# PEER routing: rescheduling the half-0 top-16 lists of heads 2 and 3 against the last query block's pieces and the first expert dot products

A Trainium2 kernel in raw Bass, reviewed for correctness before it was run.

## The reference

~~~python
import jax
import jax.numpy as jnp
from jax import lax
import numpy as np
D_MODEL = 2048
BATCH = 1
SEQ = 256
DEPTH = 1
HEAD_DIM = 128
ROPE_THETA = 10000.0
NORM_EPS = 1e-6
Q_BLOCK = 128
NEG_INF = -1e30
TINY = 1e-30
NSA_HEADS = 8
NSA_KV_GROUPS = 2
NSA_HPG = NSA_HEADS // NSA_KV_GROUPS
CMP_BLOCK = 32
CMP_STRIDE = 16
CMP_HIDDEN = 256
SEL_BLOCK = 64
SEL_TOPK = 16
SEL_Q_CHUNK = 32
FORCED_SCORE = 1e4
WINDOW = 512
FOX_HEADS = 8
PEER_HEADS = 8
PEER_N_KEYS = 128
PEER_N_EXPERTS = PEER_N_KEYS * PEER_N_KEYS
PEER_KEY_DIM = 256
PEER_HALF = PEER_KEY_DIM // 2
PEER_TOPK = 16
PEER_TOKEN_CHUNK = 128
NSA_Q_W = NSA_HEADS * HEAD_DIM
NSA_KV_W = NSA_KV_GROUPS * HEAD_DIM
NSA_GATE_W = 3 * NSA_HEADS
FOX_W = FOX_HEADS * HEAD_DIM
IN_WIDTHS = (NSA_Q_W, NSA_KV_W, NSA_KV_W, NSA_KV_W, NSA_KV_W, NSA_KV_W, NSA_KV_W, NSA_GATE_W, FOX_W, FOX_W, FOX_W, FOX_HEADS, D_MODEL, D_MODEL)
IN_TOTAL = sum(IN_WIDTHS)
kernel_name = 'nsa_fox_peer_hybrid_block'
def rms_norm(x, g):
    xf = x.astype(jnp.float32)
    y = xf * lax.rsqrt(jnp.mean(xf * xf, axis=-1, keepdims=True) + NORM_EPS)
    return (y * g.astype(jnp.float32)).astype(x.dtype)
def rope_cos_sin(pos):
    inv_freq = ROPE_THETA ** (-jnp.arange(0, HEAD_DIM, 2, dtype=jnp.float32) / HEAD_DIM)
    ang = pos.astype(jnp.float32)[:, None] * inv_freq[None, :]
    return jnp.cos(ang), jnp.sin(ang)
def apply_rope(x, cos, sin):
    half = HEAD_DIM // 2
    xf = x.astype(jnp.float32)
    x1, x2 = xf[..., :half], xf[..., half:]
    c, s = cos[None, :, None, :], sin[None, :, None, :]
    return jnp.concatenate([x1 * c - x2 * s, x2 * c + x1 * s], axis=-1).astype(x.dtype)
def masked_softmax(s, mask):
    s = jnp.where(mask, s.astype(jnp.float32), NEG_INF)
    m = jnp.max(s, axis=-1, keepdims=True)
    e = jnp.where(mask, jnp.exp(s - m), 0.0)
    return e / jnp.maximum(jnp.sum(e, axis=-1, keepdims=True), TINY)
def compress(tok, pos_emb, w1, w2):
    B, S, G, D = tok.shape
    n_chunks = S // CMP_STRIDE
    ratio = CMP_BLOCK // CMP_STRIDE
    n_blk = n_chunks - ratio + 1
    chunks = tok.reshape(B, n_chunks, CMP_STRIDE, G, D)
    blocks = jnp.concatenate([chunks[:, m:m + n_blk] for m in range(ratio)], axis=2)
    blocks = blocks + pos_emb[None, None, :, None, :]
    flat = blocks.transpose(0, 1, 3, 2, 4).reshape(B, n_blk, G, CMP_BLOCK * D)
    return jax.nn.gelu(flat @ w1) @ w2
def nsa_compressed(q, kc, vc):
    S, Nc = q.shape[1], kc.shape[1]
    s = jnp.einsum('bsghd,bngd->bghsn', q, kc) * (HEAD_DIM ** -0.5)
    t = jnp.arange(S)
    end = jnp.arange(Nc) * CMP_STRIDE + CMP_BLOCK - 1
    p = masked_softmax(s, end[None, :] <= t[:, None])
    o = jnp.einsum('bghsn,bngd->bsghd', p.astype(vc.dtype), vc)
    return o, p
def select_blocks(p_cmp):
    S, Nc = p_cmp.shape[3], p_cmp.shape[4]
    Ns = S // SEL_BLOCK
    c_start = np.arange(Nc) * CMP_STRIDE
    s_start = np.arange(Ns) * SEL_BLOCK
    overlap = (c_start[:, None] < s_start[None, :] + SEL_BLOCK) & (s_start[None, :] < c_start[:, None] + CMP_BLOCK)
    imp = jnp.einsum('bghsn,nj->bgsj', p_cmp, jnp.asarray(overlap, jnp.float32))
    t = jnp.arange(S)
    cur = t // SEL_BLOCK
    j = jnp.arange(Ns)
    forced = (j[None, :] == 0) | (j[None, :] == cur[:, None]) | (j[None, :] == cur[:, None] - 1)
    future = j[None, :] * SEL_BLOCK > t[:, None]
    score = jnp.where(forced, FORCED_SCORE, imp)
    score = jnp.where(future, NEG_INF, score)
    _, idx = lax.top_k(score, min(SEL_TOPK, Ns))
    return idx
def nsa_selected(q, k, v, idx):
    B, S, G, Hg, D = q.shape
    Ns = S // SEL_BLOCK
    n = idx.shape[-1]
    kb = k.reshape(B, Ns, SEL_BLOCK, G, D).transpose(0, 3, 1, 2, 4)
    vb = v.reshape(B, Ns, SEL_BLOCK, G, D).transpose(0, 3, 1, 2, 4)
    C = SEL_Q_CHUNK
    nC = S // C
    qc = q.reshape(B, nC, C, G, Hg, D).transpose(1, 0, 2, 3, 4, 5)
    ic = idx.reshape(B, G, nC, C, n).transpose(2, 0, 1, 3, 4)
    gather = jax.vmap(jax.vmap(lambda tab, ix: tab[ix]))
    scale = HEAD_DIM ** -0.5
    def chunk(args):
        qi, ii, c0 = args
        kg = gather(kb, ii)
        vg = gather(vb, ii)
        s = jnp.einsum('bcghd,bgcnkd->bghcnk', qi, kg) * scale
        tq = c0 + jnp.arange(C)
        kpos = ii[..., None] * SEL_BLOCK + jnp.arange(SEL_BLOCK)
        mask = (kpos <= tq[None, None, :, None, None]).reshape(B, G, 1, C, n * SEL_BLOCK)
        p = masked_softmax(s.reshape(B, G, Hg, C, n * SEL_BLOCK), mask).reshape(B, G, Hg, C, n, SEL_BLOCK)
        return jnp.einsum('bghcnk,bgcnkd->bcghd', p.astype(vg.dtype), vg)
    o = lax.map(chunk, (qc, ic, jnp.arange(nC) * C))
    return o.transpose(1, 0, 2, 3, 4, 5).reshape(B, S, G, Hg, D)
def nsa_window(q, k, v):
    B, S, G, Hg, D = q.shape
    nQ = S // Q_BLOCK
    L = Q_BLOCK + WINDOW
    kp = jnp.pad(k, ((0, 0), (WINDOW, 0), (0, 0), (0, 0)))
    vp = jnp.pad(v, ((0, 0), (WINDOW, 0), (0, 0), (0, 0)))
    qb = q.reshape(B, nQ, Q_BLOCK, G, Hg, D).transpose(1, 0, 2, 3, 4, 5)
    scale = HEAD_DIM ** -0.5
    def blk(args):
        qi, i = args
        start = i * Q_BLOCK
        ki = lax.dynamic_slice_in_dim(kp, start, L, axis=1)
        vi = lax.dynamic_slice_in_dim(vp, start, L, axis=1)
        s = jnp.einsum('bqghd,bkgd->bghqk', qi, ki) * scale
        tq = start + jnp.arange(Q_BLOCK)
        spos = start - WINDOW + jnp.arange(L)
        diff = tq[:, None] - spos[None, :]
        mask = (spos[None, :] >= 0) & (diff >= 0) & (diff < WINDOW)
        p = masked_softmax(s, mask)
        return jnp.einsum('bghqk,bkgd->bqghd', p.astype(vi.dtype), vi)
    o = lax.map(blk, (qb, jnp.arange(nQ)))
    return o.transpose(1, 0, 2, 3, 4, 5).reshape(B, S, G, Hg, D)
def fox_attention(q, k, v, log_f):
    B, S, H, D = q.shape
    nQ = S // Q_BLOCK
    c = lax.cumsum(log_f, axis=1).transpose(0, 2, 1)
    qb = q.reshape(B, nQ, Q_BLOCK, H, D).transpose(1, 0, 2, 3, 4)
    cb = c.reshape(B, H, nQ, Q_BLOCK).transpose(2, 0, 1, 3)
    scale = D ** -0.5
    kpos = jnp.arange(S)
    def blk(args):
        qi, ci, i = args
        s = jnp.einsum('bqhd,bkhd->bhqk', qi, k).astype(jnp.float32) * scale + ci[..., None] - c[:, :, None, :]
        tq = i * Q_BLOCK + jnp.arange(Q_BLOCK)
        p = masked_softmax(s, kpos[None, :] <= tq[:, None])
        return jnp.einsum('bhqk,bkhd->bqhd', p.astype(v.dtype), v)
    o = lax.map(blk, (qb, cb, jnp.arange(nQ)))
    return o.transpose(1, 0, 2, 3, 4).reshape(B, S, H, D)
def peer(x, w_query, sub_keys_1, sub_keys_2, expert_down, expert_up):
    B, S, D = x.shape
    T = B * S
    xt = x.reshape(T, D)
    q = (xt @ w_query).reshape(T, PEER_HEADS, PEER_KEY_DIM)
    s1 = jnp.einsum('thd,hkd->thk', q[..., :PEER_HALF], sub_keys_1).astype(jnp.float32)
    s2 = jnp.einsum('thd,hkd->thk', q[..., PEER_HALF:], sub_keys_2).astype(jnp.float32)
    v1, i1 = lax.top_k(s1, PEER_TOPK)
    v2, i2 = lax.top_k(s2, PEER_TOPK)
    cand = (v1[..., :, None] + v2[..., None, :]).reshape(T, PEER_HEADS, PEER_TOPK * PEER_TOPK)
    cand_idx = (i1[..., :, None] * PEER_N_KEYS + i2[..., None, :]).reshape(T, PEER_HEADS, PEER_TOPK * PEER_TOPK)
    top_s, pos = lax.top_k(cand, PEER_TOPK)
    eidx = jnp.take_along_axis(cand_idx, pos, axis=-1)
    g = jax.nn.softmax(top_s, axis=-1)
    C = PEER_TOKEN_CHUNK
    nC = T // C
    HK = PEER_HEADS * PEER_TOPK
    def chunk(args):
        xi, ei, gi = args
        u = expert_down[ei]
        a = jax.nn.gelu(jnp.einsum('cd,ced->ce', xi, u)).astype(jnp.float32)
        w = (a * gi).astype(xi.dtype)
        return jnp.einsum('ce,ced->cd', w, expert_up[ei])
    out = lax.map(chunk, (xt.reshape(nC, C, D), eidx.reshape(nC, C, HK), g.reshape(nC, C, HK)))
    return out.reshape(B, S, D)
def setup_inputs(seed: int = 0) -> dict:
    key = jax.random.key(seed)
    ks = jax.random.split(key, 24)
    f32 = jnp.float32
    def nrm(k, shape, scale):
        return jax.random.normal(k, shape, f32) * scale
    return {
        'x': nrm(ks[0], (BATCH, SEQ, D_MODEL), 1.0),
        'norm_mix_gain': 1.0 + nrm(ks[1], (DEPTH, D_MODEL), 0.05),
        'w_in': nrm(ks[2], (DEPTH, D_MODEL, IN_TOTAL), D_MODEL ** -0.5),
        'nsa_gate_bias': nrm(ks[3], (DEPTH, NSA_GATE_W), 0.1),
        'fox_forget_bias': 3.0 + nrm(ks[4], (DEPTH, FOX_HEADS), 0.5),
        'merge_gate_bias': nrm(ks[5], (DEPTH, 2 * D_MODEL), 0.1),
        'k_cmp_pos': nrm(ks[6], (DEPTH, CMP_BLOCK, HEAD_DIM), 0.1),
        'k_cmp_w1': nrm(ks[7], (DEPTH, CMP_BLOCK * HEAD_DIM, CMP_HIDDEN), (CMP_BLOCK * HEAD_DIM) ** -0.5),
        'k_cmp_w2': nrm(ks[8], (DEPTH, CMP_HIDDEN, HEAD_DIM), CMP_HIDDEN ** -0.5),
        'v_cmp_pos': nrm(ks[9], (DEPTH, CMP_BLOCK, HEAD_DIM), 0.1),
        'v_cmp_w1': nrm(ks[10], (DEPTH, CMP_BLOCK * HEAD_DIM, CMP_HIDDEN), (CMP_BLOCK * HEAD_DIM) ** -0.5),
        'v_cmp_w2': nrm(ks[11], (DEPTH, CMP_HIDDEN, HEAD_DIM), CMP_HIDDEN ** -0.5),
        'w_up_nsa': nrm(ks[12], (DEPTH, NSA_Q_W, D_MODEL), NSA_Q_W ** -0.5),
        'w_up_fox': nrm(ks[13], (DEPTH, FOX_W, D_MODEL), FOX_W ** -0.5),
        'w_out': nrm(ks[14], (DEPTH, D_MODEL, D_MODEL), D_MODEL ** -0.5),
        'norm_ffn_gain': 1.0 + nrm(ks[15], (DEPTH, D_MODEL), 0.05),
        'peer_w_query': nrm(ks[16], (DEPTH, D_MODEL, PEER_HEADS * PEER_KEY_DIM), D_MODEL ** -0.5),
        'peer_sub_keys_1': nrm(ks[17], (DEPTH, PEER_HEADS, PEER_N_KEYS, PEER_HALF), PEER_HALF ** -0.5),
        'peer_sub_keys_2': nrm(ks[18], (DEPTH, PEER_HEADS, PEER_N_KEYS, PEER_HALF), PEER_HALF ** -0.5),
        'peer_expert_down': nrm(ks[19], (DEPTH, PEER_N_EXPERTS, D_MODEL), D_MODEL ** -0.5),
        'peer_expert_up': nrm(ks[20], (DEPTH, PEER_N_EXPERTS, D_MODEL), 0.5),
        'norm_final_gain': 1.0 + nrm(ks[21], (D_MODEL,), 0.05),
    }
def reference(x, norm_mix_gain, w_in, nsa_gate_bias, fox_forget_bias, merge_gate_bias, k_cmp_pos, k_cmp_w1, k_cmp_w2, v_cmp_pos, v_cmp_w1, v_cmp_w2, w_up_nsa, w_up_fox, w_out, norm_ffn_gain, peer_w_query, peer_sub_keys_1, peer_sub_keys_2, peer_expert_down, peer_expert_up, norm_final_gain):
    B, S, _ = x.shape
    cos_t, sin_t = rope_cos_sin(jnp.arange(S))
    n_cmp = S // CMP_STRIDE - CMP_BLOCK // CMP_STRIDE + 1
    cos_c, sin_c = rope_cos_sin(jnp.arange(n_cmp) * CMP_STRIDE + CMP_BLOCK - 1)
    split_at = np.cumsum(np.array(IN_WIDTHS))[:-1].tolist()
    def grp(a):
        return a.reshape(B, S, NSA_KV_GROUPS, HEAD_DIM)
    for l in range(DEPTH):
        h = rms_norm(x, norm_mix_gain[l])
        proj = jnp.einsum('bsd,de->bse', h, w_in[l])
        (q_n, k_c, v_c, k_s, v_s, k_w, v_w, g_n, q_f, k_f, v_f, f_f, g_a, g_b) = jnp.split(proj, split_at, axis=-1)
        q_n = apply_rope(q_n.reshape(B, S, NSA_HEADS, HEAD_DIM), cos_t, sin_t).reshape(B, S, NSA_KV_GROUPS, NSA_HPG, HEAD_DIM)
        kc = apply_rope(compress(grp(k_c), k_cmp_pos[l], k_cmp_w1[l], k_cmp_w2[l]), cos_c, sin_c)
        vc = compress(grp(v_c), v_cmp_pos[l], v_cmp_w1[l], v_cmp_w2[l])
        o_cmp, p_cmp = nsa_compressed(q_n, kc, vc)
        idx = select_blocks(p_cmp)
        o_sel = nsa_selected(q_n, apply_rope(grp(k_s), cos_t, sin_t), grp(v_s), idx)
        o_win = nsa_window(q_n, apply_rope(grp(k_w), cos_t, sin_t), grp(v_w))
        gates = jax.nn.sigmoid(g_n + nsa_gate_bias[l]).reshape(B, S, NSA_KV_GROUPS, NSA_HPG, 3)
        o_nsa = (gates[..., 0:1] * o_cmp + gates[..., 1:2] * o_sel + gates[..., 2:3] * o_win).reshape(B, S, NSA_Q_W)
        log_f = jax.nn.log_sigmoid((f_f + fox_forget_bias[l]).astype(jnp.float32))
        o_fox = fox_attention(q_f.reshape(B, S, FOX_HEADS, HEAD_DIM), k_f.reshape(B, S, FOX_HEADS, HEAD_DIM), v_f.reshape(B, S, FOX_HEADS, HEAD_DIM), log_f).reshape(B, S, FOX_W)
        merged = (jax.nn.sigmoid(g_a + merge_gate_bias[l, :D_MODEL]) * (o_nsa @ w_up_nsa[l])
                  + jax.nn.sigmoid(g_b + merge_gate_bias[l, D_MODEL:]) * (o_fox @ w_up_fox[l]))
        x = x + merged @ w_out[l]
        x = x + peer(rms_norm(x, norm_ffn_gain[l]), peer_w_query[l], peer_sub_keys_1[l], peer_sub_keys_2[l], peer_expert_down[l], peer_expert_up[l])
    return rms_norm(x, norm_final_gain)
_drawn_inputs = setup_inputs
def setup_inputs(seed=0):
    import zlib
    import numpy as np
    out = dict(_drawn_inputs(seed))
    spreads = {}
    factors = {'nsa_gate_bias': 2.92, 'k_cmp_pos': 4.273}
    for name, (base, spread) in spreads.items():
        noise = np.random.default_rng([zlib.crc32(name.encode()), seed]).standard_normal(out[name].shape)
        drawn = base * np.exp(spread * noise) if base else spread * noise
        out[name] = jnp.asarray(drawn.astype(out[name].dtype))
    for name, factor in factors.items():
        out[name] = (out[name] * factor).astype(out[name].dtype)
    return out
~~~

## The kernel before

This version passed the check below.

Parts that the change does not touch are left out, as marked.

~~~python
from contextlib import ExitStack
import numpy as np
import concourse.bass as bass
from concourse import mybir
F32 = mybir.dt.float32
F32R = mybir.dt.float32r
U32 = mybir.dt.uint32
I16 = mybir.dt.int16
ALU = mybir.AluOpType
ACT = mybir.ActivationFunctionType
AX_X = mybir.AxisListType.X
P = 128
SEQ = 256
D = 2048
HALVES = SEQ // P
HD = 128
ROT = HD // 2
KC = D // P
NSA_H, GROUPS, HPG = 8, 2, 4
FOX_H = 8
CMP_STRIDE, CMP_BLOCK, CMP_HID = 16, 32, 256
NCMP = SEQ // CMP_STRIDE - CMP_BLOCK // CMP_STRIDE + 1
CMP_ROWS = 32
SCALE = float(HD) ** -0.5
EPS = 1e-6
NEG = -1e30
TINY = 1e-30
GELU_C0, GELU_C1 = 0.7978845608028654, 0.044715
PEER_H, NKEYS, TOPK = 8, 128, 16
SLOTS = PEER_H * TOPK
LOWEST = -3.0e38
Q_N, KV_C, KV_S, KV_W, G_N = 0, 1024, 1536, 2048, 2560
Q_F, V_F, F_F, G_A = 2584, 4632, 5656, 5664
NGATE = 3 * NSA_H
CT = {}
def _columns():
    at = 0
    for name, n in (("ident", P), ("tri", P), ("mask", 384), ("cos", HALVES * ROT), ("sin", HALVES * ROT),
                    ("cosc", ROT), ("sinc", ROT), ("c01", HALVES * NCMP), ("cneg", HALVES * NCMP),
                    ("iota", TOPK), ("augsel", FOX_H), ("fold", CMP_ROWS)):
        CT[name] = (at, at + n)
        at += n
    return at
NCONST = _columns()
def const_table():
    t = np.zeros((P, NCONST + NKEYS), np.float32)
    t[:, NCONST:] = np.arange(NKEYS)
    def put(name, a):
        lo, hi = CT[name]
        t[:a.shape[0], lo:hi] = a.reshape(a.shape[0], -1)
    i = np.arange(P)
    put("ident", np.eye(P, dtype=np.float32))
    put("tri", (i[:, None] <= i[None, :]).astype(np.float32))
    causal = np.where(i[None, :] <= i[:, None], 0.0, NEG)
    put("mask", np.concatenate([causal, np.zeros((P, P)), causal], axis=1))
    freq = np.float32(10000.0) ** (-np.arange(0, HD, 2, dtype=np.float32) / np.float32(HD))
    ang = np.arange(SEQ, dtype=np.float32)[:, None] * freq[None, :]
    put("cos", np.cos(ang).reshape(HALVES, P, ROT).transpose(1, 0, 2))
    put("sin", np.sin(ang).reshape(HALVES, P, ROT).transpose(1, 0, 2))
    end = np.arange(NCMP) * CMP_STRIDE + CMP_BLOCK - 1
    angc = end.astype(np.float32)[:, None] * freq[None, :]
    put("cosc", np.cos(angc))
    put("sinc", np.sin(angc))
    seen = (end[None, None, :] <= (i[:, None, None] + P * np.arange(HALVES)[None, :, None]))
    put("c01", seen.astype(np.float32))
    put("cneg", np.where(seen, 0.0, NEG))
    put("iota", np.tile(np.arange(TOPK), (P, 1)))
    sel = np.zeros((2 * FOX_H, FOX_H))
    for h in range(FOX_H):
        sel[h, h] = sel[FOX_H + h, h] = 1.0
    put("augsel", sel)
    put("fold", np.tile(np.eye(CMP_ROWS), (P // CMP_ROWS, 1)))
    return t
PIECES = 4
KPP = 4
GATES0, UPS0, OUT0, QRY0, NBLK = 11, 19, 23, 27, 31
CMP_AFTER = 4
W_IN_COL = [Q_N, Q_N + 512, KV_C, KV_S, KV_W, Q_F, Q_F + 512, Q_F + 1024, Q_F + 1536, V_F, V_F + 512]
TRANSPOSED = {2, 5, 6, 7, 8}
UNITS = [("fox", h) for h in range(FOX_H)] + [(b, h) for h in range(NSA_H) for b in ("sel", "win")]
NU = len(UNITS)
NSETUP, NLATE = 6, 6
P_RING = 4
CMP_FOLD, CMP_HIDT, CMP_KVC, CMP_KCT = 1, 2, 3, 4
GS = 8
GPH = SLOTS // GS
RING = 8
LATE_H = 4
DENSE = (SLOTS, LATE_H * TOPK)
LATE = SLOTS - DENSE[1]
NG = (DENSE[0] + DENSE[1]) // GS
SPREAD_G = SLOTS // GS
NUM1_AT = 17
X0_AT = 51
X1_BLOCK, X1_DOT = 8, 138
W1_AT = 26
XRES_AT = 29
PE_SLOTS = tuple(range(9, 121, 3))
EARLY_AT = (114, 122, 130)
DIAG_BEHIND = 7
PE_RING = 4
ROUNDS = 4
WARM = 2
SCORES_1_AT = 45
NUM0_AT = 57
LISTS, SUMS, END = "lists", "sums", "end"
TOPK_AT = {(1, SUMS): 10, (1, END): 14}
TOPK_AT.update({u: 19 + 23 * j // 5 for j, u in enumerate(
    (k, *part) for k in range(2, 8) for part in ((LISTS, 0), (LISTS, 1), (SUMS,), (END,)))})
FIRST_DOTS = 9
SOFT_LAST_AT = 4
LATE_AT = (42, 50, 58, 66, 74, 82)
LATE_FREE = (0, 0, 0, 0, 16, 32)
LATE_A = 32
IDLE = 1
WHOLE = 8
POOL_FROM = 3
LATE_SKIPS = (104, 112, 120)
LATE_FIRST = 125
RESIDUAL_AT = NKEYS - 8
ROW_AT = 72
PRE = 1
QUARTER = D // 4
BT = 4
NB = P // BT
PAIRS = P // 2
QUADS = P // 4
QSLOTS = SLOTS // 4
LAST_SIX = 139
TOP_A, TOP_B = 4, 4
NCAND = TOP_A * TOPK + (TOPK - TOP_A) * TOP_B
NB1 = QUADS // BT
NBX = NB + NB1
def build(nc, x, norm_mix_gain, w_in, nsa_gate_bias, fox_forget_bias, merge_gate_bias, k_cmp_pos, k_cmp_w1,
          k_cmp_w2, v_cmp_pos, v_cmp_w1, v_cmp_w2, w_up_nsa, w_up_fox, w_out, norm_ffn_gain, peer_w_query,
          peer_sub_keys_1, peer_sub_keys_2, peer_expert_down, peer_expert_up, norm_final_gain, consts, out):
    with ExitStack() as ctx:
        def sem(name):
            return ctx.enter_context(nc.semaphore(name))
        base = -(-nc.sbuf_base // 512) * 512
        def at(name, shape, kb, dt=F32):
            n = int(np.prod(shape[1:])) * 4
            assert base + kb * 1024 + n <= nc.sbuf_usable_end, name
            return nc.alloc_sbuf_tensor_at(name, shape, dt, offset=int(base + kb * 1024))
        ct = at("ct", [P, NCONST], 0)
        cols = at("cols", [P, P], 4.5)
        rows = at("rows", [64, 2, P], 5)
        ones = at("ones", [P, P], 6)
        small = at("small", [P, 704], 6.5)
        keep = at("keep", [P, 192], 9.25)
        MERGE_B, MIX_G, FFN_G, KPOS, VPOS = 0, 32, 48, 64, 96
        cut = [0]
        def tile(*dims, dt=F32, parts=P):
            n = int(np.prod(dims))
            a = small[0:parts, cut[0]:cut[0] + n]
            cut[0] += n
            assert cut[0] <= 704
            if len(dims) > 1:
                names = "abcd"[:len(dims)]
                a = a.rearrange(f"p ({' '.join(names)}) -> p {' '.join(names)}", **dict(zip(names, dims)))
            return a if dt == F32 else a.bitcast(dt)
        def const(name, parts=P):
            lo, hi = CT[name]
            return ct[0:parts, lo:hi]
        ident = const("ident")
        act_both = at("act_both", [P, 2, KC, SEQ], 10, F32R)
        act_hi, act_lo = act_both[:, 0], act_both[:, 1]
        raw = at("raw", [P, PIECES, KPP, 512], 42)
        w_hi = at("w_hi", [P, 2, KPP, 512], 74, F32R)
        w_lo = at("w_lo", [P, 2, KPP, 512], 90, F32R)
        qkfT = at("qkfT", [P, 2 * FOX_H, SEQ], 106)
        vf = at("vf", [P, HALVES, 1024], 122)
        kvsw = at("kvsw", [P, HALVES, 2, 4, HD], 130)
        gateT = at("gateT", [P, 32, SEQ], 106)
        keysT = at("keysT", [P, 2 * PEER_H, NKEYS], 106)
        keys = at("keys", [P, 2, PEER_H, HD], 114)
        ffn_row = at("ffn_row", [P, D], 122)
# ... lines 178 to 205 left out
        DOWN_AT = [42 + 8 * r if r < 4 else 8 * r - 22 for r in range(RING)] + list(EARLY_AT)
# ... lines 207 to 245 left out
        U_AT = (154, 162, 194, 138)
# ... lines 247 to 296 left out
        psum = ctx.enter_context(nc.psum_tensor("psum", [P, 8, 512], F32))
# ... lines 298 to 376 left out
        ks_ps = sem("ks_ps")
        topk_read = sem("topk_read")
        soft_in = sem("soft_in")
        soft_exp = sem("soft_exp")
# ... lines 381 to 425 left out
        OUT_COLS = (slice(0, D // 2), slice(D // 2, D))
# ... lines 427 to 439 left out
        X_BANKS = ((2, 3, 4, 5), (2, 3, 4, 5, 6, 7))
        def x_bank(n0, k):
            return X_BANKS[n0 > 0][k % len(X_BANKS[n0 > 0])]
        SCORE_BANKS = ((2, 3, 6, 7), (4, 5, 6, 7))
# ... lines 444 to 476 left out
        LATE_OPS = 2 * LATE - PRE
# ... lines 478 to 480 left out
        def last_down(r):
            return max([d for d in range(len(down_slot)) if down_slot[d] == r and r < 4], default=NG * GS - 1)
        late_slot, late_turn, late_before = [], [], []
        last_op = {}
# ... lines 485 to 575 left out
        def _(pe):
# ... lines 577 to 604 left out
            def tr_piece(hi, lo, ahi, alo, k0, bank, nk):
                for k in range(KPP):
                    kk = k0 + k
                    for c in range(4):
                        o = psum[:, bank + c // 2, (c % 2) * SEQ:(c % 2 + 1) * SEQ]
                        cs = slice(c * P, (c + 1) * P)
                        first = kk == 0 and c % 2 == 0
                        mm(o, hi[:, k, cs], ahi[:, kk, :], start=first, stop=False)
                        mm(o, hi[:, k, cs], alo[:, kk, :], start=False, stop=False)
# ... lines 614 to 623 left out
            def weight_block(b, par, kind, before=None, behind=None):
                bank = 2 * par if kind in ("nat", "tr") else 4 * (1 - par)
                for p in range(PIECES):
                    if before:
                        before(p)
                    pe.wait_ge(lo_done, b * 4 + (p + 1))
                    if kind == "out" and p == PIECES - 1:
                        pe.wait_ge(mer_lo, 4)
                    hi, lo = w_hi[:, p % 2], w_lo[:, p % 2]
# ... lines 633 to 650 left out
            def after(b):
# ... lines 652 to 666 left out
                if b == 4:
# ... lines 668 to 674 left out
                    for kv in range(2):
                        for p in range(PIECES):
                            pe.wait_ge(cmp_loaded[PIECES * kv + p], 16)
                            w1 = cmp_w[PIECES * kv + p]
                            for r in range(8):
                                at_ = CMP_ROWS * (r % 4)
                                last = mm(psum[at_:at_ + CMP_ROWS, 6 + kv, 0:CMP_HID], flat[:, kv, 8 * p + r, :], w1[:, r, :],
                                          start=p == 0 and r < 4, stop=p == PIECES - 1 and r >= 4)
                            last.then_inc(cmp_used, 1)
                if b == 5:
# ... lines 685 to 747 left out
            def block_scores(p):
# ... lines 749 to 754 left out
                for h in range(NSA_H):
                    last = mm(psum[:, 7, (half * NSA_H + h) * 16:(half * NSA_H + h) * 16 + NCMP],
                              qnT[:, h, half * P:(half + 1) * P], kcT[:, h // HPG, :],
                              start=half == 0 and h == 0, stop=True)
                if half == 1:
                    last.then_inc(cs_ps, 1)
# ... lines 761 to 768 left out
            def score(u):
# ... lines 770 to 775 left out
                S = psum[:, u % 2, :]
# ... lines 777 to 800 left out
            def pv(u):
# ... lines 802 to 804 left out
                begins = kind != "win"
                if begins and hs >= 2:
                    pe.wait_ge(o_lo_done, hs - 1)
                if kind == "sel":
# ... lines 809 to 871 left out
                last.then_inc(ks_ps, 1)
            def first_queries():
                bank = 4 * (1 - QRY0 % 2)
                for p in range(PIECES):
                    head, k0 = p // 2, 8 * (p % 2)
                    if p == 0:
                        transpose_x(xn, KC, range(0, 8))
                    if p == 1:
                        transpose_x(xn, KC, range(12, 16))
                    pe.wait_ge(lo_done, QRY0 * 4 + p + 1)
                    hi, lo = by_head(w_hi[:, p % 2]), by_head(w_lo[:, p % 2])
                    for k in range(8):
                        kk = k0 + k
                        if p == 0 and k == 4:
                            transpose_x(xn, KC, range(8, 12))
                        if p < 2 and k % 4 == 0:
                            pe.wait_ge(act_lo_done, KC + kk + 4)
                        if p == 2 and k == 4:
                            pe.wait_ge(actA, QRY0 - 7)
                            head_scores(0)
                        for c in range(2):
                            o, cs = psum[:, bank + head, c * SEQ:(c + 1) * SEQ], slice(c * P, (c + 1) * P)
                            mm(o, hi[:, k, cs], act_hi[:, kk, :], start=kk == 0 and c == 0, stop=False)
                            mm(o, hi[:, k, cs], act_lo[:, kk, :], start=False, stop=False)
                            last = mm(o, lo[:, k, cs], act_hi[:, kk, :], start=False, stop=kk == KC - 1)
                    last.then_inc(piece_used, 1)
            def scores_behind(c):
                def behind(p):
                    if p == 0:
                        pe.wait_ge(actA, QRY0 + c - 8)
                        pe.wait_ge(dveA, QRY0 + c - 8)
                        if c == 1:
                            head_scores(1)
                        else:
                            key_scores(0, c - 1).then_inc(ks_ps, 1)
                return behind
            pe.wait_ge(dveA, QRY0 - 9)
            first_queries()
            for c in range(1, 4):
                pe.wait_ge(dveA, QRY0 + c - 9)
                if c >= 2:
                    pe.wait_ge(actA, QRY0 + c - 9)
                weight_block(QRY0 + c, (QRY0 + c) % 2, "qry", behind=scores_behind(c))
            pe.wait_ge(actA, NBLK - 8)
            pe.wait_ge(dveA, NBLK - 8)
            key_scores(0, 3).then_inc(ks_ps, 1)
            def key_scores_1():
                pe.wait_ge(topk_read, 4)
                for vh in range(PEER_H):
                    n_, t0 = (4, P + QUADS * (vh // 2)) if vh < 4 else (2, P + PAIRS)
                    h, nt = vh % 2 if vh < 4 else vh - 4, P // n_
                    for l in range(2):
                        col = 2 * vh + l
                        for g in range(n_):
                            j = 2 * (PEER_H // n_ * g + h) + l
                            last = mm(psum[g * nt:(g + 1) * nt, SCORE_BANKS[1][col // 4],
                                           (col % 4) * NKEYS:(col % 4 + 1) * NKEYS],
                                      qT[:, j, t0:t0 + nt], keysT[:, j, :], start=True, stop=True)
                last.then_inc(ks_ps, 1)
            def turn(src, k0, r):
                if r >= 2:
                    pe.wait_ge(rT_done, r - 1)
                for k in range(4):
                    ins = nc.tensor.transpose(psum[:, r % 2, k * P:(k + 1) * P], src[:, (k0 + k) * P:(k0 + k + 1) * P], ident)
                ins.then_inc(rT_ps, 1)
            def products(n_, q):
                r = round_of(n_, q)
                pe.wait_ge(rT_done, r + 1)
                if q == 0 and n_ >= 2:
                    pe.wait_ge(diag_done, n_ - 1)
                for k in range(4):
                    last = mm(psum[:, 2 + n_ % 2, 0:P], rT[:, r % ROUNDS, k, :], xT[:, 4 * q + k, :],
                              start=q == 0 and k == 0, stop=q == 3 and k == 3)
                last.then_inc(rT_used, 1)
                if q == 3:
                    pe.wait_ge(rT_used, 4 * n_ + 4)
                    pe.sem_inc(dot_ps, 1)
            def x_groups(o, part, n_, q):
                nt = P // n_
                for g in range(n_):
                    last = mm(o[g * nt:(g + 1) * nt, :], ident[:, part * nt:(part + 1) * nt],
                              xn[:, 1, 512 * q:512 * q + 512], start=True, stop=True)
                return last
            def x_sets(k):
                if k >= 2:
                    pe.wait_ge(x_out, k - 1)
                part, n_ = (1, 4) if k < 4 else (1, 2)
                x_groups(psum[:, 5 + k % 2, :], part, n_, k % 4).then_inc(sel_ps, 1)
            pe.wait_ge(normed, 8)
            for q in range(4):
                turn(xn[:, 0], 4 * q, q)
            for n_, t in enumerate(PE_SLOTS):
                if t == SCORES_1_AT:
                    key_scores_1()
                if t == X0_AT:
                    for q in range(4):
                        pe.wait_ge(rT_done, X0_ROUND + q - 1)
                        x_groups(psum[:, q % 2, :], 0, 4, q).then_inc(rT_ps, 1)
                pe.wait_ge(pe_in[n_ % PE_RING], 16 * (n_ // PE_RING + 1))
                r0 = round_of(n_, 0)
                turn(pe_rows[n_ % PE_RING], 0, r0)
                turn(pe_rows[n_ % PE_RING], 4, r0 + 1)
                products(n_, 0)
                turn(pe_rows[n_ % PE_RING], 8, r0 + 2)
                products(n_, 1)
                turn(pe_rows[n_ % PE_RING], 12, r0 + 3)
                products(n_, 2)
                products(n_, 3)
                for _ in range(WARM):
                    mm(psum[:, 0, 0:P], ident, ident, start=True, stop=True)
            def weights_T():
                pe.wait_ge(w_done, 1)
                nc.tensor.transpose(psum[:, 7, 0:P], gw[0].rearrange("p h s -> p (h s)"), ident).then_inc(w_ps, 1)
            def numbers_T():
                pe.wait_ge(num_done, 2)
                pe.wait_ge(topk_read, 5)
                for l in range(2):
                    ins = mm(psum[:, 4, l * QUADS:(l + 1) * QUADS], key_q[1][:, l].rearrange("p g s -> p (g s)"), sel_r[:],
                             start=True, stop=True)
                ins.then_inc(sel_ps, 1)
            def weights_T_quads(k):
                pe.wait_ge(w_done, k + 2)
                bank = (4, 1)[k]
                mm(psum[:, bank, P:P + QUADS], gw_q[:].rearrange("p g s -> p (g s)"), sel[:], start=True, stop=True).then_inc(w_ps, 1)
            def distances(b):
                if b >= 1:
                    pe.wait_ge(dist_done, b)
                for l in range(2):
                    o = psum[:, l, :]
                    if b < NB:
                        lists, pick = key_r[:, 1 - l, :], ident_r[:, BT * b:BT * b + BT]
                    else:
                        lists, pick = key_q[0][:, 1 - l].rearrange("p g s -> p (g s)"), sel_r[:, BT * (b - NB):BT * (b - NB) + BT]
                    mm(o, lists, pick.unsqueeze(2).to_broadcast([P, BT, NKEYS]), start=True, stop=False)
                    ins = mm(o, ident_r[:], iota_neg[:].unsqueeze(1).to_broadcast([P, BT, NKEYS]), start=False, stop=True)
                ins.then_inc(dist_ps, 1)
            def spread(b):
                pe.wait_ge(oh2_ready, b + 1)
                if b >= 2:
                    pe.wait_ge(W_out, b - 1)
                for q in range(BT):
# ... lines 1013 to 1031 left out
            distances(1)
            pe.wait_ge(topk_read, 5)
            weights_T()
            pe.wait_ge(diag_done, len(PE_SLOTS))
# ... lines 1036 to 1139 left out
        def _(pool):
# ... lines 1141 to 1195 left out
            for t in (*first, *range(len(first), NG * GS + PRE)):
                half, slot = t // SLOTS, t % SLOTS
                if t in (0, TOPK) or t and slot % (2 * TOPK) == 0:
                    pool.wait_ge(eidx_done, index_sets(t))
                if t in PE_SLOTS:
# ... lines 1201 to 1203 left out
                    elif n_ < 2:
                        pool.wait_ge(piece_used, 4 * NBLK - 1 + n_)
                    else:
                        pool.wait_ge(down_used, max(d for d in range(len(order)) if down_slot[d] == RING + 4 - n_) + 1)
# ... lines 1208 to 1213 left out
                elif r < 4:
                    pool.wait_ge(lo_done, 4 * (NBLK - 1) + r + 1)
                elif r in (4, 6):
                    pool.wait_ge(piece_used, 4 * (NBLK - 1) + 2)
                elif r < RING:
                    pool.wait_ge(piece_used, 4 * NBLK)
                else:
                    pool.wait_ge(normed, 8)
# ... lines 1222 to 1248 left out
        def _(act):
            A = nc.scalar.activation
# ... lines 1251 to 1273 left out
            def hi_piece(b, p):
                act.wait_ge(raw_loaded[p], uses(b) * 16)
                if not (isinstance(b, int) and b == 0 and p < 2):
                    act.wait_ge(piece_used, b * 4 + (p - 1))
                nc.scalar.copy(w_hi[:, p % 2], raw[:, p]).then_inc(hi_done, 1)
# ... lines 1279 to 1472 left out
            hi_piece(QRY0, 3)
            for b in range(QRY0 + 1, NBLK):
                hi_piece(b, 0)
                hi_piece(b, 1)
# ... lines 1477 to 1479 left out
                hi_piece(b, 3)
            evac(NBLK - 1)
            def soft_exp_of(i, half, h0, h1):
                act.wait_ge(soft_in, i)
# ... lines 1484 to 1555 left out
            def x_groups_out(q):
                act.wait_ge(rT_ps, X0_ROUND + q + 1)
                nc.scalar.copy(x_b[0][:, 512 * q:512 * q + 512], psum[:, q % 2, :]).then_inc(rT_done, 1)
            act.wait_ge(piece_used, 4 * NBLK)
            soft_pairs([0])
            for r in range(4):
                row_out(r)
            soft_at = {k: TOPK_AT[k, END] for k in range(1, 8)}
            for n_, t in enumerate(PE_SLOTS):
                for k in [k for k in soft_at if soft_at[k] < t]:
# ... lines 1566 to 1647 left out
        def _(dve):
            V = nc.vector
# ... lines 1650 to 1764 left out
            def flat_part(kv, m):
                if kv == 0 and m == 0:
                    dve.wait_ge(actA, 3)
                    dve.wait_ge(dveA, 3)
# ... lines 1769 to 1771 left out
                for g in range(GROUPS):
                    ins = tt(flat[:, kv, rs, g * NCMP:(g + 1) * NCMP], tok[:, :, g, m:m + NCMP],
                             cols[:, pc0:pc0 + CMP_STRIDE].unsqueeze(2).to_broadcast([P, CMP_STRIDE, NCMP]), ALU.add)
                if kv == 1 and m == 1:
                    ins.then_inc(flat_done, 1)
            for b in range(GATES0):
# ... lines 1778 to 1923 left out
            def top16(lists):
# ... lines 1925 to 1934 left out
                for src, scratch, v, ix in lists:
                    seq(V.max_index(ix[:, 8:16], v[:, 8:16], scratch))
            def top_lists(half, h):
                def scores(j):
                    return psum[:, SCORE_BANKS[half][j // 4], (j % 4) * NKEYS:(j % 4 + 1) * NKEYS]
                top16([(scores(2 * h + l), list2[:, 2 * (h % 2) + l, :], val[:, half, h, l, :], ind[:, half, h, l, :])
                       for l in range(2)])
                settle()
                if h % 2 == 1 and (half == 0 or h == PEER_H - 1):
                    V.sem_inc(topk_read, 1)
            def top_sums(half, h0, h1):
                nh, at_ = h1 - h0, slice(h0 % 2, h0 % 2 + h1 - h0)
# ... lines 1947 to 1956 left out
            def topk_end(half, h0, h1):
# ... lines 1958 to 1962 left out
                if h1 % 2 == 0:
                    ins.then_inc(soft_in, 1)
                if half == 1 and h0 == 0:
                    dve.wait_ge(numT_done, 1)
                at_ = pos[:, half, hs]
# ... lines 1968 to 2003 left out
                V.tensor_copy(eidx[:, half, ks], eidf[:, ks]).then_inc(eidx_done, 1)
                if h1 == PEER_H and half == 0:
                    V.sem_inc(num_done, 1)
                if h1 == PEER_H and half == 1:
                    for k in range(2):
                        lists = key12[:, :, QSLOTS * k:QSLOTS * k + QSLOTS]
# ... lines 2010 to 2030 left out
            gain_rows(1)
            lo_x(KC, None, 0)
            gain_rows(2)
            lo_x(KC, None, 1)
            gain_rows(3)
            lo_piece(QRY0, 1)
            def row_dot(rows, x_, out):
                return V.tensor_tensor_reduce(out=rows[:], in0=rows[:], in1=x_, scale=1.0, scalar=0.0,
                                              op0=ALU.mult, op1=ALU.add, accum_out=out)
            def x_sets_out(k):
                dve.wait_ge(sel_ps, k + 1)
                dst = x_b[1][:] if k < 4 else xn[:, 1, :]
                V.tensor_copy(dst[:, 512 * (k % 4):512 * (k % 4) + 512], psum[:, 5 + k % 2, :]).then_inc(x_out, 1)
            def dot(t):
                d, half, slot = ring_at(t), t // SLOTS, t % SLOTS
                dve.wait_ge(down_in[down_slot[d]], 16 * down_turn[d])
                if t == SLOTS:
                    dve.wait_ge(rT_done, X0_ROUND + 4)
                if t == SLOTS + QSLOTS:
                    dve.wait_ge(x_out, 4)
                row_dot(down_rows[down_slot[d]], xn[:, 0, :] if half == 0 else x_b[slot // QSLOTS][:],
                        dots[:, half, slot:slot + 1]).then_inc(down_used, 1)
            def diag_dot(n_):
                slot = PE_SLOTS[n_]
                dve.wait_ge(dot_ps, n_ + 1)
                if n_:
                    dve.wait_ge(diag_done, n_)
                V.tensor_tensor_reduce(out=diag[:], in0=psum[:, 2 + n_ % 2, 0:P], in1=ident, scale=1.0, scalar=0.0,
                                       op0=ALU.mult, op1=ALU.add, accum_out=dots[:, 0, slot:slot + 1]).then_inc(diag_done, 1)
            lo_x(KC, None, 2)
            lo_x(KC, None, 3)
            lo_piece(QRY0, 2)
            V.tensor_copy(ident_r[:], ident)
            fours = ident.rearrange("p (g t) -> p g t", g=4)
            seq(V.tensor_reduce(quad[:], fours, AX_X, ALU.add))
            seq(tt(sel[:], fours[:, 0], fours[:, 1], ALU.add))
            for g in (2, 3):
                settle()
                seq(tt(sel[:], sel[:], fours[:, g], ALU.add))
            settle()
            V.tensor_copy(sel_r[:], sel[:])
            ts(iota_neg[:], iota128[:], -1.0, None, ALU.mult).then_inc(tables_done, 1)
            V.tensor_copy(iota16, const("iota").unsqueeze(2).to_broadcast([P, TOPK, 2 * TOPK]))
            lo_piece(QRY0, 3)
            dve.wait_ge(ks_ps, 1)
            top_lists(0, 0)
            lo_piece(QRY0 + 1, 0)
            top_sums(0, 0, 1)
            evac(QRY0)
            lo_piece(QRY0 + 1, 1)
            topk_end(0, 0, 1)
            lo_piece(QRY0 + 1, 2)
            dve.wait_ge(ks_ps, 2)
            top_lists(0, 1)
            lo_piece(QRY0 + 1, 3)
            dot(0)
            lo_piece(QRY0 + 2, 0)
            dot(1)
            top_sums(0, 1, 2)
            evac(QRY0 + 1)
            lo_piece(QRY0 + 2, 1)
            dot(2)
            lo_piece(QRY0 + 2, 2)
            topk_end(0, 1, 2)
            lo_piece(QRY0 + 2, 3)
            dot(3)
            lo_piece(NBLK - 1, 0)
            dot(4)
            evac(NBLK - 2)
            lo_piece(NBLK - 1, 1)
            dve.wait_ge(ks_ps, 3)
            top_lists(0, 2)
            lo_piece(NBLK - 1, 2)
            dot(5)
            top_lists(0, 3)
            lo_piece(NBLK - 1, 3)
            dot(6)
            dot(7)
            dot(8)
            evac(NBLK - 1)
            def gelu_inner(a, g1, g2):
                seq(tt(g1, a, a, ALU.mult))
                settle()
                seq(ts(g2, g1, GELU_C1, 1.0, ALU.mult, ALU.add))
                settle()
                tt(g1, g2, a, ALU.mult).then_inc(inner_done, 1)
            def gelu_outer(turn, a, g, g1, g2, done):
                dve.wait_ge(tanh_done, turn)
                seq(stt(g1, g2, 1.0, a, ALU.add, ALU.mult))
                settle()
                stt(g, g1, 0.5, g, ALU.mult, ALU.mult).then_inc(done, 1)
            def weights_0():
                dve.wait_ge(down_used, SLOTS - len(PE_SLOTS))
                dve.wait_ge(diag_done, len(PE_SLOTS))
                g1, g2 = (pabf[:, l].rearrange("p h s -> p (h s)") for l in range(2))
                a = dots[:, 0, :]
                gelu_inner(a, g1, g2)
                gelu_outer(1, a, gw[0].rearrange("p h s -> p (h s)"), g1, g2, w_done)
            def quad_inner(k):
                cs = slice(QSLOTS * k, QSLOTS * k + QSLOTS)
                dve.wait_ge(down_used, SLOTS + QSLOTS * (k + 1) - len(PE_SLOTS))
                g1, g2 = (pabf[:, l].rearrange("p h s -> p (h s)")[:, cs] for l in range(2))
                gelu_inner(dots[:, 1, cs], g1, g2)
            def quad_outer(k):
                cs = slice(QSLOTS * k, QSLOTS * k + QSLOTS)
                g1, g2 = (pabf[:, l].rearrange("p h s -> p (h s)")[:, cs] for l in range(2))
                g = gw[1].rearrange("p h s -> p (h s)")[:, cs]
                dve.wait_ge(tanh_done, k + 2)
                seq(stt(g1, g2, 1.0, dots[:, 1, cs], ALU.add, ALU.mult))
                settle()
                seq(stt(g, g1, 0.5, g, ALU.mult, ALU.mult))
                settle()
                dve.wait_ge(wT_done, k + 1)
                tt(gw_q[:], g.unsqueeze(1).to_broadcast([P, 4, QSLOTS]), quad[:].unsqueeze(2).to_broadcast([P, 4, QSLOTS]),
                   ALU.mult).then_inc(w_done, 1)
            def rows_pairs(b):
                dve.wait_ge(W_ps, NBX + b - 1)
                n2 = numT[:, 1, BT * b:BT * b + BT].unsqueeze(2).to_broadcast([P, BT, NKEYS])
                tt(oh[:, 0, b % 2], iota128[:].unsqueeze(1).to_broadcast([P, BT, NKEYS]), n2, ALU.is_equal)
            def weighted_pairs(b):
                for q in range(BT - (b >= POOL_FROM)):
                    t = BT * b + q
                    ins = ts(oh[:, 1, b % 2, q, :], iota128[:], numT[:, 0, t:t + 1], wT_q[:, 1, t:t + 1],
                             ALU.is_equal, ALU.mult)
                ins.then_inc(oh_ready, 1)
            def u_low(i):
                m = split(i)
                dve.wait_ge(u_hi_done, m + 1)
                tt(u_lo[i % 4][:], u_raw[i % 4][:], f32(u_hi[:, m % 2, :]), ALU.subtract).then_inc(u_lo_done, 1)
            def late_dot(j):
                r = late_slot[j]
                dve.wait_ge(late_in[r], 16 * late_turn[j])
                row_dot(late_rows[r], xn[:, 1, :], late_dots[:, j + PRE:j + PRE + 1]).then_inc(late_used, 1)
            def late_add(j):
                r, slot = late_slot[j], DENSE[1] + j - (LATE - PRE)
                w = gw[1].rearrange("p h s -> p (h s)")[:, slot:slot + 1]
                dve.wait_ge(late_in[r], 16 * late_turn[j])
                dve.wait_ge(late_used, j)
                if j == LATE_OPS - 1:
                    for c in range(4):
                        cs = slice(512 * c, 512 * c + 512)
                        stt(late_sum[:, cs], late_rows[r][:, cs], w, late_sum[:, cs], ALU.mult, ALU.add).then_inc(late_used, 1)
                    return
                if j == LATE - PRE:
                    ts(late_sum[0:PAIRS], late_rows[r][0:PAIRS], w[0:PAIRS], None, ALU.mult)
                    ins = stt(late_sum[PAIRS:P], late_rows[r][PAIRS:P], w[PAIRS:P], xres[PAIRS:P, 1, :], ALU.mult, ALU.add)
                else:
                    ins = stt(late_sum[:], late_rows[r][:], w, late_sum[:], ALU.mult, ALU.add)
                ins.then_inc(late_used, 1)
# ... lines 2180 to 2242 left out
            def behind_dot(t):
                if t == 2 * GS:
                    topk_weights(1, 0, 0, 2)
                for (k, *part), at_ in TOPK_AT.items():
                    half, h = k // 4, 2 * (k % 4)
                    if part[0] == END and at_ + 2 * GS == t and k < 7:
                        topk_weights(k + 1, half, h, h + 2)
                    if at_ != t:
                        continue
                    if part[0] == LISTS:
                        dve.wait_ge(ks_ps, k + 2 if half == 0 else 6)
                        top_lists(half, h + part[1])
                    elif part[0] == SUMS:
                        top_sums(half, h, h + 2)
                    else:
                        topk_end(half, h, h + 2)
            for G in range(NG):
                for q in range(GS):
                    if G == SPREAD_G and q == 2:
                        dve.wait_ge(numT_done, 1)
                        dve.wait_ge(wT_done, 1)
# ... lines 2264 to 2266 left out
                    if t not in PE_SLOTS:
                        dot(t)
                    if t - DIAG_BEHIND in PE_SLOTS:
                        diag_dot(PE_SLOTS.index(t - DIAG_BEHIND))
# ... lines 2271 to 2301 left out
            for i in range(1, NKEYS):
                if i in late_chunks and i >= LATE_FIRST:
                    late_op(late_chunks.index(i))
                if not whole(i):
                    c_low(i)
                    u_low(i)
                if i in late_chunks and i < LATE_FIRST:
                    late_op(late_chunks.index(i))
            for j in range(len(late_chunks), LATE_OPS):
# ... lines 2311 to 2313 left out
_INS = ['x', 'norm_mix_gain', 'w_in', 'nsa_gate_bias', 'fox_forget_bias', 'merge_gate_bias', 'k_cmp_pos', 'k_cmp_w1',
# ... lines 2315 to 2317 left out
def kernel(**inputs):
# ... lines 2319 to 2322 left out
    for name in _INS:
        a = np.ascontiguousarray(inputs[name])
        arrays[f"in_{name}_dram"] = a
        args.append(nc.dram_tensor(f"in_{name}_dram", a.shape, mybir.dt.from_np(a.dtype), kind="ExternalInput").ap())
    table = const_table()
    arrays["in_consts_dram"] = table
    args.append(nc.dram_tensor("in_consts_dram", table.shape, F32, kind="ExternalInput").ap())
    args.append(nc.dram_tensor("out_0_dram", (1, SEQ, D), F32, kind="ExternalOutput").ap())
# ... lines 2331 to 2334 left out
~~~

## The change

The change takes the list work of heads 2 and 3 off the Vector engine's path through the last query weight block, so the low-part pieces that the Tensor engine waits for arrive sooner. Dots 5 to 7 fill the gaps between those pieces. Head 2's lists follow the last piece, and head 3's lists move behind dot 10, with the sums one step later. The Tensor engine waits for the lists to be read before its second diagonal product overwrites their score bank.

~~~diff
--- before.py
+++ after.py
@@ -103,9 +103,9 @@
 WARM = 2
 SCORES_1_AT = 45
 NUM0_AT = 57
 LISTS, SUMS, END = "lists", "sums", "end"
-TOPK_AT = {(1, SUMS): 10, (1, END): 14}
+TOPK_AT = {(1, LISTS, 1): 10, (1, SUMS): 11, (1, END): 14}
 TOPK_AT.update({u: 19 + 23 * j // 5 for j, u in enumerate(
     (k, *part) for k in range(2, 8) for part in ((LISTS, 0), (LISTS, 1), (SUMS,), (END,)))})
 FIRST_DOTS = 9
 SOFT_LAST_AT = 4
@@ -938,8 +938,10 @@
                 r = round_of(n_, q)
                 pe.wait_ge(rT_done, r + 1)
                 if q == 0 and n_ >= 2:
                     pe.wait_ge(diag_done, n_ - 1)
+                if q == 0 and n_ == 1:
+                    pe.wait_ge(topk_read, 2)
                 for k in range(4):
                     last = mm(psum[:, 2 + n_ % 2, 0:P], rT[:, r % ROUNDS, k, :], xT[:, 4 * q + k, :],
                               start=q == 0 and k == 0, stop=q == 3 and k == 3)
                 last.then_inc(rT_used, 1)
@@ -2097,17 +2099,16 @@
             lo_piece(NBLK - 1, 0)
             dot(4)
             evac(NBLK - 2)
             lo_piece(NBLK - 1, 1)
+            dot(5)
+            lo_piece(NBLK - 1, 2)
+            dot(6)
+            dot(7)
+            lo_piece(NBLK - 1, 3)
+            dot(8)
             dve.wait_ge(ks_ps, 3)
             top_lists(0, 2)
-            lo_piece(NBLK - 1, 2)
-            dot(5)
-            top_lists(0, 3)
-            lo_piece(NBLK - 1, 3)
-            dot(6)
-            dot(7)
-            dot(8)
             evac(NBLK - 1)
             def gelu_inner(a, g1, g2):
                 seq(tt(g1, a, a, ALU.mult))
                 settle()
~~~

## The check

The check is the build for the chip, then a run in the instruction-level simulator with its race detector on. The run must end, and the outputs must be finite and agree with the reference within bounds. The ways it can end:

A. it passes
B. a data race: two accesses to the same memory (SBUF, PSUM or DRAM) that nothing orders, a PSUM bank conflict among them
C. a semaphore race: a wait that different increments can meet, or an increment or clear that is not ordered with a wait and can change what the wait sees
D. deadlock or hang: instructions wait on each other for ever, whether the build finds the cycle, the simulator stops, or the run times out
E. NaN or inf turns up in an output or on the way
F. wrong values: finite, but they differ from the reference by more than the check allows
G. a read of memory that was never written or still holds another tile's data, or an access out of bounds
H. the build refuses the kernel: no space, an operand or instruction that the hardware rules do not allow, or a check of the builder such as low-precision accumulation
I. the chip stops the program with an error

## The review, before the run

**PSUM bank 3 (the main risk).** `SCORE_BANKS[0] = (2, 3, 6, 7)` with `j = 2h + l` puts heads 0–1 in bank 2 and heads 2–3 in bank 3.
- `products` writes `psum[:, 2 + n_ % 2, 0:P]`, so n_=0 takes bank 2 and n_=1 takes bank 3.
- Before the change, bank 3 was protected indirectly. Both list reads preceded `lo_piece(NBLK - 1, 3)`, which the PE needs to finish its last block. That chain is now gone.
- Its replacement is `pe.wait_ge(topk_read, 2)` at n_=1, q=0. `topk_read` rises after odd heads of half 0, so h=1 gives 1 and h=3 gives 2. The value 2 covers both readers of bank 3.
- The increment follows `settle()`, the same form that `key_scores_1` relies on with `topk_read` 4.
- n_=0 writes bank 2. Heads 0 and 1 were read before `lo_piece(QRY0 + 1, 3)`, which the PE has consumed, so it needs no new wait.
- From n_=2, `diag_done` guards the banks, and n_=3 comes after the n_=1 wait in PE order.
- Other PE writes in the window miss bank 3. Blocks 28 and 30 use banks 4–5, block 29 and the turns use 0–1, `key_scores(0, 2)` uses 6 and `key_scores(0, 3)` uses 7. The `WARM` matmuls use bank 0.

**Cycle through the new wait.** The PE stalls at slot t=12 until DVE passes t=10.
- DVE's first wait on a product is `diag_dot(0)` at t=9+7=16, and it needs only n_=0.
- `dot(10)` needs a Pool gather that does not depend on product 1.
- The ACT softmax for k=1 is taken before t=15, after the work of t=12, and needs `soft_in` from DVE's t=14.
- No cycle results.

**`ks_ps` counts.** `head_scores(0)` gives 1, `head_scores(1)` gives 2, `key_scores(0, 1)` gives 3. The new entry `(1, LISTS, 1)` waits `k + 2 = 3` and calls `top_lists(0, 3)`. Both are correct.

**Table parsing.** `(k, *part)` already handles three-element keys. t=10 and t=11 lie past `FIRST_DOTS = 9`. `soft_at` reads `TOPK_AT[k, END]`, still 14. Pool's t=32 gather needs the indices from `topk_end(0, 2, 4)` at t=14, which is unchanged.

**Scratch and lists.** Head 2 uses `list2[0:2]` and head 3 uses `list2[2:4]`. The order lists, lists, sums, end for k=1 matches k=2..7, all on one in-order engine with `settle()` closing each list call. `list2` is already used both during the query blocks and at t≥19.

**Gather ring against the moved dots (least trusted).** Pool fills raw slot r only after `lo_done >= 4 * (NBLK - 1) + r + 1`, and DVE itself produces that count.
- `dot(5)` now precedes `lo_piece(NBLK - 1, 2)`, and `dot(6)` and `dot(7)` precede `lo_piece(NBLK - 1, 3)`.
- A hang would follow if dot 5 used raw 2 or 3, or if dot 6 or 7 used raw 3 or ring slot 5 or 7.
- The slot table and `first` are not shown. The old order forces dots 0–3 into the three early slots.
- If five dots use the early slots, dots 5–8 take raw 0, 1, 2, 3, and each comes after its own piece. Six early dots give more room. Only exactly four early dots would put dot 7 on raw 3.
- The mapping `RING + 4 - n_` hands slot 10 to the PE ring before slot 9. That fits slot 9 being used last by a later dot than slot 10.
- Slots 4 and 6 need `piece_used` 122, which depends only on the first two pieces of the last block.

**Counts and order.** `lo_done` and `down_used` still rise in the same sequence, because pieces and dots each stay in order. `evac(NBLK - 1)` still follows `lo_piece(NBLK - 1, 3)`, so the PE's final `dveA` wait is met.

**Numerics and operands.** The same instructions run on the same data. No shape or dtype changes.

Chances: A 86%, B 4%, C 1%, D 6%, E 0.5%, F 1%, G 1%, H 0.5%, I 0%.

Forecast: A

## The result

The version passed the check. It also gave the right result on a Trainium2 chip.

## An earlier try

An earlier version of this change failed with a data race:

~~~text
PsumBankConflict: PSUM bank conflict (core 0): PE WRITE(psum) and the earlier DVE READ(psum) both use PSUM bank 3, partitions 0-31, and nothing orders them: the earlier instruction is DVE instruction #581 and engine PE is only synchronized with DVE instructions through #573. Two engines may not access one 2048-byte PSUM bank within the same 32-partition quadrant at the same time, reads included and whether or not their bytes overlap (here partitions 0-127 on DVE and 0-127 on PE): the bank is one single-ported RAM per partition and the hardware does not arbitrate. On trn2 the NEFF runs to completion and NRT reports TRAINIUM_NC_ERROR_TYPE_PSUM_COLLISION (NRT_EXEC_COMPLETED_WITH_ERR, code 1004), a colliding read can return corrupted data and a colliding Activation or DVE write is mostly dropped; measured for every pairing of a PE write, an Activation read or write and a DVE read or write in one block, clean across quadrants and across banks. Order the two with a semaphore wait, or put them on different banks. (neuron-cc's scheduler fences such pairs, in a pass concourse does not run; Tile serializes the accesses to each PSUM bank.)
[cut]
~~~

From that version to this one:

~~~diff
--- before.py
+++ after.py
@@ -933,18 +933,20 @@
                     pe.wait_ge(rT_done, r - 1)
                 for k in range(4):
                     ins = nc.tensor.transpose(psum[:, r % 2, k * P:(k + 1) * P], src[:, (k0 + k) * P:(k0 + k + 1) * P], ident)
                 ins.then_inc(rT_ps, 1)
             def products(n_, q):
                 r = round_of(n_, q)
                 pe.wait_ge(rT_done, r + 1)
                 if q == 0 and n_ >= 2:
                     pe.wait_ge(diag_done, n_ - 1)
+                if q == 0 and n_ == 1:
+                    pe.wait_ge(topk_read, 2)
                 for k in range(4):
                     last = mm(psum[:, 2 + n_ % 2, 0:P], rT[:, r % ROUNDS, k, :], xT[:, 4 * q + k, :],
                               start=q == 0 and k == 0, stop=q == 3 and k == 3)
                 last.then_inc(rT_used, 1)
                 if q == 3:
                     pe.wait_ge(rT_used, 4 * n_ + 4)
                     pe.sem_inc(dot_ps, 1)
             def x_groups(o, part, n_, q):
                 nt = P // n_
~~~

## Which parts matter

Each of these was run through the same check:

- the change without its part at lines 107 to 107 (from `TOPK_AT = {(1, SUMS): 10, (1, END): 14}`) of the kernel before: read memory that it had not written, or went out of bounds ("RuntimeError: Attempt to read data for sbuf tensor val_118 (id: 75) accessed memory that's potentially conflicting with /   - kvcT_70 (line 144, ")
- the change without its part at lines 942 to 942 (from `for k in range(4):`) of the kernel before: failed with a data race ("PsumBankConflict: PSUM bank conflict (core 0): PE WRITE(psum) and the earlier DVE READ(psum) both use PSUM bank 3, partitions 0-31, and nothing orders them: the earlier instruction is DVE instruction #581 and engine PE is only synchronized with DVE instructions through #573. Two engines may not access one 2048-byte PSUM bank within the same 32-partition quadrant at the same time, reads included and whether or not their bytes overlap (here partitions 0-127 on DVE and 0-127 on PE): the bank is one single-ported RAM per partition and the hardware does not a")
- the change without its part at lines 2101 to 2109 (from `dve.wait_ge(ks_ps, 3)`) of the kernel before: failed with a data race ("PsumBankConflict: PSUM bank conflict (core 0): PE WRITE(psum) and the earlier DVE READ(psum) both use PSUM bank 3, partitions 0-31, and nothing orders them: the earlier instruction is DVE instruction #591 and engine PE is only synchronized with DVE instructions through #583. Two engines may not access one 2048-byte PSUM bank within the same 32-partition quadrant at the same time, reads included and whether or not their bytes overlap (here partitions 0-127 on DVE and 0-127 on PE): the bank is one single-ported RAM per partition and the hardware does not a")

## Why

**Score bank 3 against the second product.** `SCORE_BANKS = ((2, 3, 6, 7), (4, 5, 6, 7))`, and `top_lists` indexes it with `j // 4` for `j = 2 * h + l`. For half 0, heads 2 and 3 (j = 4 to 7) therefore read bank 3. `products` writes `psum[:, 2 + n_ % 2, 0:P]`, so n_ = 1 is the first product into bank 3.

In the old order both list reads came before `lo_piece(NBLK - 1, 3)`, and the Tensor engine needs that piece to finish the last query block. The change moves head 3 to t = 10, after that hand-over.

The new order is `pe.wait_ge(topk_read, 2)`. `topk_read` rises in half 0 after odd heads only, once per head: h = 1 gives 1 and h = 3 gives 2. The value 2 therefore means that the reads of heads 2 and 3 are over. The next product into bank 3, n_ = 3, follows in the Tensor engine's own order.

Two runs decide this point. The earlier try, without the wait, failed with a conflict between "PE WRITE(psum) and the earlier DVE READ(psum)" on bank 3. The change with only this part left out, by the printed differences the same code, failed the same way. A wait for 1 would be met by head 1's increment during the query blocks and should bring the same race (not run).

**One call per head.** The count works only if `top_lists(0, 3)` runs exactly once. With the reordering part left out, the old early call stays and the new table entry makes a second. By the code, the early call raises `topk_read` to 2, and the wait no longer covers the read at t = 10. That run failed with a conflict on bank 3.

With the table entry left out, head 3 has no call. `top_sums(0, 2, 4)` then has no lists for that head, and the run stopped on a read of `val_118`. The truncated message does not name the reading instruction.

**No cycle.** The waiter is the Tensor engine at n_ = 1, slot t = 12. The holder is the Vector engine's list call at t = 10. Before that call the Vector engine needs nothing from product 1: its first diagonal product is at t = 9 + 7 = 16 and needs n_ = 0, and the one for n_ = 1 is at t = 12 + 7 = 19.

This sets a deadline. A list call for head 3 placed after the diagonal product at t = 19 would leave the two engines waiting on each other (not run).

**Head 2.** `top_lists(0, 2)` now stands after `lo_piece(NBLK - 1, 3)` but before `evac(NBLK - 1)`. The Tensor engine waits `pe.wait_ge(dveA, NBLK - 8)` after its last block, and the printed waits fit that value being raised by this `evac`. In any case the wait for 2 covers head 2 as well.

**Scores ready and scratch.** The new entry waits `k + 2 = 3` on `ks_ps`, the value that covers heads 2 and 3. Head 2 uses `list2` entries 0 and 1, and head 3 uses 2 and 3. The sums move from t = 10 to t = 11 and stay behind the lists. The end stays at t = 14.

**Not settled.** The map from dots 5 to 8 to gather slots is left out. The passing run shows that no dot waits on a piece the Vector engine has yet to free, but not by what margin. No run shows whether the change is faster.

## On a chip

The version also gave the right result on a Trainium2 chip. A right result there would not by itself prove the order: the Trainium skill's page "PSUM — Partial Sum Buffer" says that the hardware does not arbitrate a bank collision and reports it only where the accesses overlap in time. The confidence in bank 3 therefore rests on the wait in the code and on the race detector's runs.

## The review in hindsight

The forecast was right. The deciding step was the pairing of the removed order with its replacement: bank 3 was protected by the last piece, "That chain is now gone", and "The value 2 covers both readers of bank 3". The earlier try and the run without the wait confirm that this line is what holds the version up.

One point can be added. The chain through `lo_piece(NBLK - 1, 3)` is gone for both heads, as the review says, but head 2's read still precedes `evac(NBLK - 1)`, which the Tensor engine's last `dveA` wait appears to follow. The conclusion does not depend on it.

The cycle argument names t = 16 as the Vector engine's first need of a product. It leaves out the deadline that the new wait sets for head 3's lists, the diagonal product for n_ = 1 at t = 19. The gather ring, named as least trusted, gave no trouble. Its slot count stayed an inference, since the slot table is left out.

## What to carry to other kernels

When a read moves later in one engine's program, find the hand-over that used to order it before the next write of its PSUM bank, and check whether the read still stands in front of it. If not, check what else orders the two, such as a wait whose count cannot be reached before the last moved read has completed, and check that the reading engine does not first need something that comes behind that wait; here the runs without the wait failed with a bank conflict. A moved call must be removed from its old place and added at the new one together: with the new call missing the run stopped on a read of `val_118`, and the run with the old order left in beside the new entry failed with a bank conflict again.
